# Regrouping the RMS-norm statistics of the first projection into three chains, with the first transposed casts moved earlier

A Trainium2 kernel in raw Bass, reviewed for correctness before it was run.

## The reference

~~~python
import math
import jax
import jax.numpy as jnp
from jax import lax
import numpy as np
D_MODEL = 1024
BATCH = 1
SEQ = 2048
DEPTH = 2
CHUNK = 64
HEAD_DIM = 64
RMS_EPS = 1e-6
ATTN_SCALE = HEAD_DIM ** -0.5
A_HEADS = 4
A_V_DIM = 2 * HEAD_DIM
A_QK = A_HEADS * 2 * HEAD_DIM
A_WIDTH = A_HEADS * A_V_DIM
A_Q_BLOCK = 128
B_HEADS = 8
B_KV_HEADS = 2
B_GROUP = B_HEADS // B_KV_HEADS
B_WIDTH = B_HEADS * HEAD_DIM
B_KV = B_KV_HEADS * HEAD_DIM
WINDOW = 128
WINDOW_CHUNKS = WINDOW // CHUNK
T5_BUCKETS = 32
T5_MAX_DIST = 128
C_HEADS = 16
C_WIDTH = C_HEADS * HEAD_DIM
C_LEFT_CHUNKS = 8
C_BAND = (C_LEFT_CHUNKS + 1) * CHUNK
C_REL_CLIP = 128
EVEN_SIZES = (A_QK, A_QK, A_WIDTH, A_WIDTH, B_WIDTH, B_KV, B_KV, B_WIDTH)
EVEN_IN = 2 * A_QK + 2 * A_WIDTH + 2 * B_WIDTH + 2 * B_KV
EVEN_OUT = A_WIDTH + B_WIDTH
ODD_IN = 4 * C_WIDTH
N_EVEN = (DEPTH + 1) // 2
N_ODD = DEPTH // 2
kernel_name = 'chunk_causal_hybrid_diffattn_swa_chunkattn'
def rms_norm(x, g):
    xf = x.astype(jnp.float32)
    y = xf * lax.rsqrt(jnp.mean(xf * xf, axis=-1, keepdims=True) + RMS_EPS)
    return (y * g.astype(jnp.float32)).astype(x.dtype)
def t5_bucket(rel):
    nb = T5_BUCKETS // 2
    max_exact = nb // 2
    ret = jnp.where(rel > 0, nb, 0)
    n = jnp.abs(rel)
    nf = jnp.maximum(n, 1).astype(jnp.float32)
    large = max_exact + (jnp.log(nf / max_exact) / math.log(T5_MAX_DIST / max_exact)
                         * (nb - max_exact)).astype(jnp.int32)
    large = jnp.minimum(large, nb - 1)
    return ret + jnp.where(n < max_exact, n, large)
def diff_attention(q, k, v, bias_table, lam_p, subln_g, lam_init):
    bsz, seq = q.shape[0], q.shape[1]
    nblk = seq // A_Q_BLOCK
    q = q.transpose(0, 2, 3, 1, 4)
    k = k.transpose(0, 2, 3, 1, 4)
    v = v.transpose(0, 2, 1, 3)
    lp = lam_p.astype(jnp.float32)
    lam = jnp.exp(jnp.sum(lp[0] * lp[1])) - jnp.exp(jnp.sum(lp[2] * lp[3])) + lam_init
    qb = q.reshape(bsz, A_HEADS, 2, nblk, A_Q_BLOCK, HEAD_DIM).transpose(3, 0, 1, 2, 4, 5)
    kpos = jnp.arange(seq)
    def block(args):
        qi, i = args
        qpos = i * A_Q_BLOCK + jnp.arange(A_Q_BLOCK)
        rel = kpos[None, :] - qpos[:, None]
        bias = bias_table[t5_bucket(rel)].astype(jnp.float32).transpose(2, 0, 1)[:, None]
        allowed = (kpos[None, :] // CHUNK) <= (qpos[:, None] // CHUNK)
        s = jnp.einsum('bhmqd,bhmkd->bhmqk', qi, k,
                       preferred_element_type=jnp.float32) * ATTN_SCALE + bias
        p = jax.nn.softmax(jnp.where(allowed, s, -jnp.inf), axis=-1)
        attn = p[:, :, 0] - lam * p[:, :, 1]
        return jnp.einsum('bhqk,bhkd->bhqd', attn.astype(v.dtype), v)
    o = lax.map(block, (qb, jnp.arange(nblk)))
    o = o.transpose(1, 0, 3, 2, 4).reshape(bsz, seq, A_HEADS, A_V_DIM)
    o = rms_norm(o, subln_g) * (1.0 - lam_init)
    return o.reshape(bsz, seq, A_WIDTH)
def swa_sink_attention(q, k, v, bias_table, sinks):
    bsz, seq = q.shape[0], q.shape[1]
    nc = seq // CHUNK
    pad = (WINDOW_CHUNKS - 1) * CHUNK
    qc = q.reshape(bsz, nc, CHUNK, B_KV_HEADS, B_GROUP, HEAD_DIM)
    def band(t):
        tp = jnp.pad(t, ((0, 0), (pad, 0), (0, 0), (0, 0))).reshape(
            bsz, nc + WINDOW_CHUNKS - 1, CHUNK, B_KV_HEADS, HEAD_DIM)
        return jnp.concatenate([tp[:, j:j + nc] for j in range(WINDOW_CHUNKS)], axis=2)
    kb, vb = band(k), band(v)
    koff = jnp.arange(WINDOW) - pad
    rel = koff[None, :] - jnp.arange(CHUNK)[:, None]
    bias = bias_table[t5_bucket(rel)].astype(jnp.float32).transpose(2, 0, 1).reshape(
        B_KV_HEADS, B_GROUP, 1, CHUNK, WINDOW)
    valid = (jnp.arange(nc)[:, None] * CHUNK + koff[None, :]) >= 0
    s = jnp.einsum('bcqhgd,bckhd->bhgcqk', qc, kb,
                   preferred_element_type=jnp.float32) * ATTN_SCALE + bias
    s = jnp.where(valid[:, None, :], s, -jnp.inf)
    sink = jnp.broadcast_to(sinks.astype(jnp.float32).reshape(1, B_KV_HEADS, B_GROUP, 1, 1, 1),
                            s.shape[:-1] + (1,))
    p = jax.nn.softmax(jnp.concatenate([s, sink], axis=-1), axis=-1)[..., :WINDOW]
    o = jnp.einsum('bhgcqk,bckhd->bcqhgd', p.astype(v.dtype), vb)
    return o.reshape(bsz, seq, B_WIDTH)
def chunk_attention(q, k, v, rel_table):
    bsz, seq = q.shape[0], q.shape[1]
    nc = seq // CHUNK
    pad = C_LEFT_CHUNKS * CHUNK
    qc = q.reshape(bsz, nc, CHUNK, C_HEADS, HEAD_DIM).transpose(1, 0, 3, 2, 4)
    kp = jnp.pad(k, ((0, 0), (pad, 0), (0, 0), (0, 0))).transpose(0, 2, 1, 3)
    vp = jnp.pad(v, ((0, 0), (pad, 0), (0, 0), (0, 0))).transpose(0, 2, 1, 3)
    koff = jnp.arange(C_BAND) - pad
    rel = jnp.clip(koff[None, :] - jnp.arange(CHUNK)[:, None], -C_REL_CLIP, C_REL_CLIP) + C_REL_CLIP
    bias = rel_table[:, rel].astype(jnp.float32)
    def one_chunk(args):
        qi, c = args
        start = c * CHUNK
        kb = lax.dynamic_slice_in_dim(kp, start, C_BAND, axis=2)
        vb = lax.dynamic_slice_in_dim(vp, start, C_BAND, axis=2)
        s = jnp.einsum('bhqd,bhkd->bhqk', qi, kb,
                       preferred_element_type=jnp.float32) * ATTN_SCALE + bias
        s = jnp.where((start + koff) >= 0, s, -jnp.inf)
        p = jax.nn.softmax(s, axis=-1)
        return jnp.einsum('bhqk,bhkd->bhqd', p.astype(vb.dtype), vb)
    o = lax.map(one_chunk, (qc, jnp.arange(nc)))
    return o.transpose(1, 0, 3, 2, 4).reshape(bsz, seq, C_WIDTH)
def setup_inputs(seed: int = 0) -> dict:
    key = jax.random.key(seed)
    ks = jax.random.split(key, 12)
    def nrm(k, shape, scale):
        return jax.random.normal(k, shape, jnp.float32) * scale
    return {
        'x': nrm(ks[0], (BATCH, SEQ, D_MODEL), 1.0),
        'norm_g': 1.0 + nrm(ks[1], (DEPTH, D_MODEL), 0.02),
        'final_g': 1.0 + nrm(ks[2], (D_MODEL,), 0.02),
        't5_table': nrm(ks[3], (T5_BUCKETS, A_HEADS + B_HEADS), 0.2),
        'w_in_even': nrm(ks[4], (N_EVEN, D_MODEL, EVEN_IN), D_MODEL ** -0.5),
        'w_out_even': nrm(ks[5], (N_EVEN, EVEN_OUT, D_MODEL), EVEN_OUT ** -0.5),
        'lam_params': nrm(ks[6], (N_EVEN, 4, HEAD_DIM), 0.1),
        'subln_g': 1.0 + nrm(ks[7], (N_EVEN, A_V_DIM), 0.02),
        'sinks': nrm(ks[8], (N_EVEN, B_HEADS), 0.5),
        'w_in_odd': nrm(ks[9], (N_ODD, D_MODEL, ODD_IN), D_MODEL ** -0.5),
        'w_out_odd': nrm(ks[10], (N_ODD, C_WIDTH, D_MODEL), C_WIDTH ** -0.5),
        'c_rel_bias': nrm(ks[11], (N_ODD, C_HEADS, 2 * C_REL_CLIP + 1), 0.2),
    }
def reference(x, norm_g, final_g, t5_table, w_in_even, w_out_even, lam_params,
              subln_g, sinks, w_in_odd, w_out_odd, c_rel_bias):
    bsz, seq = x.shape[0], x.shape[1]
    even_splits = np.cumsum(EVEN_SIZES)[:-1].tolist()
    for layer in range(DEPTH):
        i = layer // 2
        h = rms_norm(x, norm_g[layer])
        if layer % 2 == 0:
            u = h @ w_in_even[i]
            aq, ak, av, ag, bq, bk, bv, bg = jnp.split(u, even_splits, axis=-1)
            lam_init = 0.8 - 0.6 * math.exp(-0.3 * layer)
            a_out = diff_attention(
                aq.reshape(bsz, seq, A_HEADS, 2, HEAD_DIM),
                ak.reshape(bsz, seq, A_HEADS, 2, HEAD_DIM),
                av.reshape(bsz, seq, A_HEADS, A_V_DIM),
                t5_table[:, :A_HEADS], lam_params[i], subln_g[i], lam_init)
            b_out = swa_sink_attention(
                bq.reshape(bsz, seq, B_HEADS, HEAD_DIM),
                bk.reshape(bsz, seq, B_KV_HEADS, HEAD_DIM),
                bv.reshape(bsz, seq, B_KV_HEADS, HEAD_DIM),
                t5_table[:, A_HEADS:], sinks[i])
            mixed = jnp.concatenate([a_out * jax.nn.silu(ag), b_out * jax.nn.silu(bg)], axis=-1)
            y = mixed @ w_out_even[i]
        else:
            u = h @ w_in_odd[i]
            cq, ck, cv, cg = jnp.split(u, 4, axis=-1)
            c_out = chunk_attention(
                cq.reshape(bsz, seq, C_HEADS, HEAD_DIM),
                ck.reshape(bsz, seq, C_HEADS, HEAD_DIM),
                cv.reshape(bsz, seq, C_HEADS, HEAD_DIM),
                c_rel_bias[i])
            y = (c_out * jax.nn.silu(cg)) @ w_out_odd[i]
        x = x + y
    return rms_norm(x, final_g)
_drawn_inputs = setup_inputs
def setup_inputs(seed=0):
    import zlib
    import numpy as np
    out = dict(_drawn_inputs(seed))
    spreads = {}
    factors = {'norm_g': 4.019, 'final_g': 7.758, 'subln_g': 8.0, 'sinks': 64.0, 'c_rel_bias': 7.612}
    for name, (base, spread) in spreads.items():
        noise = np.random.default_rng([zlib.crc32(name.encode()), seed]).standard_normal(out[name].shape)
        drawn = base * np.exp(spread * noise) if base else spread * noise
        out[name] = jnp.asarray(drawn.astype(out[name].dtype))
    for name, factor in factors.items():
        out[name] = (out[name] * factor).astype(out[name].dtype)
    return out
~~~

## The kernel before

This version passed the check below.

Parts that the change does not touch are left out, as marked.

~~~python
from contextlib import ExitStack
import concourse.bass as bass
from concourse import mybir
F32 = mybir.dt.float32
F32R = mybir.dt.float32r
ALU = mybir.AluOpType
ACT = mybir.ActivationFunctionType
AX = mybir.AxisListType
P = 128
SEQ, D = 2048, 1024
KC = D // P
TILES = SEQ // P
BLK = 512
NBLK = SEQ // BLK
TPB = BLK // P
HD = 64
EPS = 1e-6
SCALE = HD ** -0.5
A_HEADS, B_HEADS, B_GROUP, C_HEADS = 4, 8, 4, 16
BUCKETS, MAX_DIST = 32, 128
CLIP = 128
LAM_INIT = 0.2
MASKED = 1.0e30
HIGHEST = 3.0e38
NEAR = 2 * P
REL = 383
ROW = 384
SLAB = 256
# ... lines 29 to 44 left out
def stand(eng, held):
    eng.sem_inc(held, 1)
def sharpen(nc, link, inv, mean, work):
    link(nc.vector.tensor_tensor(work, inv, inv, ALU.mult))
    link(nc.vector.tensor_tensor(work, work, mean, ALU.mult))
    link(nc.vector.tensor_scalar(work, work, -0.5, 1.5, ALU.mult, ALU.add))
    link(nc.vector.tensor_tensor(inv, inv, work, ALU.mult))
class Stage:
# ... lines 53 to 58 left out
    def sb(self, name, shape, dt=F32):
        return self.ctx.enter_context(self.nc.sbuf_tensor(f"{self.name}_{name}", shape, dt))
    def ps(self, name, shape):
        return self.ctx.enter_context(self.nc.psum_tensor(f"{self.name}_{name}", shape, F32))
    def sem(self, name):
        self.semaphores.append(self.ctx.enter_context(self.nc.semaphore(f"{self.name}_{name}")))
# ... lines 65 to 67 left out
def project(nc, before, name, keep, x_dram, g_dram, w_dram, w_loaded, blocks, slabs, scr, held, ahead, src=None, ready=None):
    with ExitStack() as ctx:
        st = Stage(nc, ctx, name, before)
        norm = g_dram is not None
        HK, HT = KC // 2, BLK
        PASSES = SEQ // (2 * HT)
# ... lines 74 to 88 left out
        XS = 4
# ... lines 90 to 125 left out
        N = len(slabs)
        G = PASSES * N
        PAIRS = TPB
        PREP = TILES // PASSES if norm else 0
        QUADS = ((0, 0), (1, 1), (1, 0), (0, 1))
# ... lines 131 to 134 left out
        LENT, LAID = (4, 5), (6, 7)
        ORDER = (A11, S2, S1, A12, A22, S3, S4)
        LAST, NEXT = N - 1, N
        SUMS, DS = (4 * PAIRS, 0) if norm else (3 * PAIRS, PAIRS)
# ... lines 139 to 172 left out
        STEPS = [(0, o) for o in range(6)] + [(1, A11), (0, S4)] + [(1, o) for o in range(1, 7)]
# ... lines 174 to 183 left out
                return rows_of(acc[(4 * LAST + side) % 6])
            if late == 0 and o in (S2, A12, A22):
                return rows_of(acc[(4 * LAST + 4 + side) % 6])
            return turned[side]
        def sum_of(q, o):
            if norm:
                return 2 * q + (1 if o == S1 else 2) if o in (S1, S2) else (2 if o == S3 else 3) * PAIRS + q + 1
            return (S2, S3, S4).index(o) * PAIRS + q + 1
        def rows_of(bank):
            return bank[:, :].rearrange("p (c t) -> p c t", t=P)
        def tokens_of(q):
            return slice(q % PAIRS * P, (q % PAIRS + 1) * P)
        def pair_cols(q):
            return slice(q, q + TPB + 1, TPB)
        def block_of(n):
            e, quad = divmod(n, 4)
            p, s = divmod(e, N)
            rows, cols = QUADS[quad]
            return blocks[2 * slabs[s] + cols], p * 2 * HT + rows * HT
        kinds = [block_of(n)[0][0] for n in range(4 * G)]
        seconds = [sum(k != "v" for k in kinds[:n]) for n in range(4 * G + 1)]
        vs = [n for n in range(4 * G) if kinds[n] == "v"]
        v_index = {n: i for i, n in enumerate(vs)}
        V = len(vs) // PASSES
        TAKEN = (2, 4, 5, 6)
        MADE = (1, 4, 5, 6, 8, 10, 11)
        MADE_SUMS = (0, 2, 1, 0, 3, 4, 0)
# ... lines 211 to 222 left out
        def _(pool):
            st.clear_before(pool)
            def load_weights(e):
                first = slabs[e % N] * SLAB
                pool.dma_start(raw[e % 2], w_v[:, :, first:first + SLAB]).then_inc(w_loaded[e % 2], 16)
            def low(e, k):
                pool.wait_ge(w_cast, 7 * e + k + 1)
                nc.gpsimd.tensor_tensor(w_lo[:, k, :, :], w_source(e, k), w_hi[:, k, :, :].bitcast(F32), ALU.subtract).then_inc(w_made, 1)
# ... lines 231 to 255 left out
            def head_first(q):
                a11, a12, a21, a22 = (cube(half) for half in halves_of(q))
                pool.wait_ge(xn_done, 2 * q + 1)
                nc.gpsimd.tensor_tensor(operand_of(q, S1), a21, a22, ALU.add).then_inc(pool_sums, 1)
            def head_second(q):
                a11, a12, a21, a22 = (cube(half) for half in halves_of(q))
# ... lines 262 to 268 left out
            def head_third(q):
                a11, a12, a21, a22 = (cube(half) for half in halves_of(q))
                if q >= 2:
                    pool.wait_ge(x_turned, turn_at(q - 2, A11) + 1)
                    pool.wait_ge(pool_sums, sum_of(q - 2, S3))
                nc.gpsimd.tensor_tensor(operand_of(q, S3), a11, a21, ALU.subtract).then_inc(pool_sums, 1)
# ... lines 275 to 429 left out
        @block.scalar
        def _(act):
            def square(b, t, junk):
                arrived(act, b)
                place = x_buf[b[1] % XS] if isinstance(b, tuple) else tile_at(b)
                nc.scalar.activation(junk, place, ACT.Square, accum_out=ssq[:, t:t + 1]).then_inc(sq_done, 1)
            early_junk = acc_ps[:, 0:2, :].rearrange("p a b -> p (a b)")
            late_junk = f_all[:, 2:4, :].rearrange("p a n -> p (a n)")
            def square_first(q):
                square(2 * q, tile_of(2 * q), early_junk)
            def square_second(q):
                square(2 * q + 1, tile_of(2 * q + 1), acc_ps[:, 2:4, :].rearrange("p a b -> p (a b)"))
            def root_pair(q):
                act.wait_ge(mean_done, q + 1)
                nc.scalar.activation(root[:, pair_cols(q)], mean[:, pair_cols(q)], ACT.Sqrt).then_inc(root_done, 1)
            def high(q, o):
                if q >= PAIRS:
                    act.wait_ge(mm_done, 7 * LAST + o + 1)
                act.wait_ge(x_turned, turn_at(q, o) + 1)
                nc.scalar.activation(a_hi[o][:, :, tokens_of(q)], bank_of(q, o)[:, :, :], ACT.Copy).then_inc(cast, 1)
            def high_early(o):
                high(PAIRS, o)
                high(PAIRS + 1, o)
            def high_late(o):
                high(PAIRS + 2, o)
                high(PAIRS + 3, o)
            def cast_weights(e, k):
                if e >= G:
# ... lines 458 to 464 left out
            def leave(n):
# ... lines 466 to 477 left out
                act.wait_ge(taken, taken_at(n))
                if kind == "qk":
                    nc.scalar.activation(hi_out[:, buf, :], full_out[:, buf, :], ACT.Copy, scale=factor).then_inc(act_done, 1)
                else:
                    nc.scalar.activation(lo_out[:, buf, :].bitcast(F32), full_out[:, buf, :], ACT.Sigmoid).then_inc(act_done, 1)
            def high_head(o):
                for q in range(PAIRS):
                    high(q, o)
            if norm:
                for q in range(PAIRS):
                    square_first(q)
                    square_second(q)
                    root_pair(q)
                cast_weights(0, 0)
            else:
                cast_weights(0, 0)
            high_head(A11)
            cast_weights(0, 1)
            cast_weights(0, 2)
            high_head(S2)
            act.wait_ge(mm_done, 1)
            nc.scalar.activation(first_sum[:, :], acc[0][:, :], ACT.Copy).then_inc(copied, 1)
            high_head(S1)
            cast_weights(0, 3)
            high_head(A12)
            cast_weights(0, 4)
            high_head(A22)
            leave(0)
            high_head(S3)
            cast_weights(0, 5)
            cast_weights(0, 6)
            high_head(S4)
            leave(1)
            for k in range(3):
# ... lines 512 to 516 left out
            for e in range(1, G):
# ... lines 518 to 524 left out
                if last:
                    high_early(A11)
                cast_weights(e + 1, 0)
                if following:
                    high_late(S1)
                if e >= 1 and kinds[4 * e - 1] == "v":
                    leave(4 * e - 1)
                if last:
                    high_early(S2)
                cast_weights(e + 1, 1)
                if last:
                    high_early(S1)
                if following:
                    high_late(A12)
                cast_weights(e + 1, 2)
                if p == 0 and norm and 2 <= s <= PREP + 1:
                    t = 2 * TPB + s - 2
                    act.wait_ge(mean_done, PAIRS + s - 1)
                    nc.scalar.activation(root[:, t:t + 1], mean[:, t:t + 1], ACT.Sqrt).then_inc(root_done, 1)
                if last:
                    high_early(A12)
                if following:
                    high_late(S3)
                if not turns[0]:
                    leave(4 * e)
                cast_weights(e + 1, 3)
                if last:
                    high_early(S3)
                if following:
                    high_late(A22)
# ... lines 555 to 559 left out
                if last:
                    high_early(A22)
                    high_late(A11)
                if following:
                    high_late(S4)
# ... lines 565 to 581 left out
                        act.wait_ge(x_turned, 7 * PAIRS)
                    square(("prep", s - 1), t, late_junk)
                if norm and p == 1 and s == 1:
                    act.wait_ge(dots_set, 1)
                    nc.scalar.activation(edots, dots, ACT.Exp).then_inc(exps_set, 1)
        @block.vector
        def _(dve):
            links = [0]
            def link(ins):
                links[0] += 1
                ins.then_inc(inv_done, 1)
                dve.wait_ge(inv_done, links[0])
            def invert(cols):
                link(nc.vector.reciprocal(inv[:, cols], root[:, cols]))
                sharpen(nc, link, inv[:, cols], mean[:, cols], root[:, cols])
            def mean_of(cols):
                nc.vector.tensor_scalar(mean[:, cols], ssq[:, cols], 1.0 / D, EPS, ALU.mult, ALU.add).then_inc(mean_done, 1)
            def scale(x, t):
                nc.vector.scalar_tensor_tensor(out=x, in0=x, scalar=inv[:, t:t + 1], in1=g_sb[:, :], op0=ALU.mult, op1=ALU.mult).then_inc(xn_done, 1)
            def mean_pair(q):
                dve.wait_ge(sq_done, 2 * q + 2)
                mean_of(pair_cols(q))
            def invert_pair(q):
                dve.wait_ge(root_done, q + 1)
                invert(pair_cols(q))
            def scale_one(b):
                if b == 0:
                    dve.wait_ge(g_loaded, 16)
                scale(tile_at(b), tile_of(b))
            def low(q, o):
                dve.wait_ge(cast, turn_at(q, o) + 1)
                nc.vector.tensor_tensor(a_lo[o][:, :, tokens_of(q)], bank_of(q, o)[:, :, :], a_hi[o][:, :, tokens_of(q)].bitcast(F32), ALU.subtract).then_inc(split, 1)
            def low_early(o):
                low(PAIRS, o)
                low(PAIRS + 1, o)
            def low_late(o):
                low(PAIRS + 2, o)
                low(PAIRS + 3, o)
            def first_sum_of(q):
                a11, a12, a21, a22 = (cube(half) for half in halves_of(q))
                arrived(dve, 2 * q)
                nc.vector.tensor_tensor(operand_of(q, S1), a21, a22, ALU.add).then_inc(dve_sums, 1)
            def early_first_sums():
                dve.wait_ge(x_turned, 7 * PAIRS)
                if norm:
                    dve.wait_ge(sq_done, 2 * PAIRS + PREP)
                for side in range(2):
                    q = PAIRS + side
                    a11, a12, a21, a22 = (cube(half) for half in halves_of(q))
                    arrived(dve, 2 * q)
                    arrived(dve, 2 * q + 1)
                    nc.vector.tensor_tensor(operand_of(q, S1), a21, a22, ALU.add).then_inc(dve_sums, 1)
            def early_second_sums():
                for side in range(2):
# ... lines 636 to 650 left out
            def late_sums():
                for side in range(2):
# ... lines 653 to 657 left out
                    dve.wait_ge(dve_sums, DS + 3 + side)
                    nc.vector.tensor_tensor(operand_of(q, S1), a21, a22, ALU.add).then_inc(dve_sums, 1)
                for side in range(2):
                    q = PAIRS + 2 + side
# ... lines 662 to 695 left out
            def fill_last():
                nc.vector.tensor_copy(row_c[:, 0:CLIP - 1], tab_c[:, 0:1].to_broadcast([C_HEADS, CLIP - 1]))
                chained(nc.vector.tensor_copy(row_c[:, CLIP - 1:REL], tab_c[:, 0:REL - CLIP + 1]))
                far = BUCKETS // 2 - 1
                nc.vector.tensor_scalar(row_a, row_a, tab_a[:, far:far + 1], -1.0, ALU.subtract, ALU.mult).then_inc(rows_set, 1)
                nc.vector.tensor_scalar(row_b, row_b, -1.0, None, ALU.mult).then_inc(rows_set, 1)
                nc.vector.tensor_scalar(row_c, row_c, tab_c[:, 0:1], -1.0, ALU.subtract, ALU.mult).then_inc(rows_set, 1)
                chained(nc.vector.tensor_scalar(keep["sink"][:, :], keep["sink"][:, :], -1.0, None, ALU.mult))
                nc.vector.tensor_scalar(keep["sub_g"][:, :], sub_g, 1.0 - LAM_INIT, None, ALU.mult)
                dve.wait_ge(exps_set, 1)
                chained(nc.vector.tensor_tensor(keep["nlam"][:, :], edots[:, 1:2], edots[:, 0:1], ALU.subtract))
                chained(nc.vector.tensor_scalar(keep["nlam"][:, :], keep["nlam"][:, :], -LAM_INIT, None, ALU.add))
            def room(n):
                if n < 2:
# ... lines 710 to 714 left out
            def second(n):
                (kind, factor, dest, at), first = block_of(n)
                buf = n % 2
                if kind == "v":
                    return
                dve.wait_ge(act_done, n + 1)
                if kind == "qk":
                    nc.vector.scalar_tensor_tensor(out=lo_out[:, buf, :], in0=full_out[:, buf, :], scalar=factor, in1=hi_out[:, buf, :].bitcast(F32),
                                                   op0=ALU.mult, op1=ALU.subtract).then_inc(dve_done, 1)
                else:
                    nc.vector.tensor_tensor(hi_out[:, buf, :].bitcast(F32), full_out[:, buf, :], lo_out[:, buf, :].bitcast(F32), ALU.mult).then_inc(dve_done, 1)
            def low_head(o):
                for q in range(PAIRS):
                    low(q, o)
            if norm:
                for q in range(PAIRS):
                    mean_pair(q)
                    invert_pair(q)
                    scale_one(2 * q)
                    scale_one(2 * q + 1)
                low_head(A11)
            else:
                for q in range(PAIRS):
                    first_sum_of(q)
                    low(q, A11)
            low_head(S2)
            low_head(S1)
            x, y, z, w = acc[0:4]
            dve.wait_ge(mm_done, 2)
            dve.wait_ge(copied, 1)
            nc.vector.tensor_tensor(near_sum[:, :], y[:, :], first_sum[:, :], ALU.add).then_inc(taken, 1)
            low_head(A12)
            low_head(A22)
            dve.wait_ge(mm_done, 4)
            nc.vector.tensor_copy(full_out[:, 0, :], x[:, :]).then_inc(taken, 1)
            low_head(S3)
            second(0)
            dve.wait_ge(mm_done, 5)
            nc.vector.tensor_tensor(far_sum[:, :], y[:, :], first_sum[:, :], ALU.add).then_inc(taken, 1)
            dve.wait_ge(taken, 3)
            nc.vector.tensor_tensor(full_out[:, 1, :], z[:, :], far_sum[:, :], ALU.add).then_inc(taken, 1)
            low_head(S4)
            second(1)
            for k in range(3):
                low_weights(k)
            dve.wait_ge(mm_done, 6)
            room(2)
            nc.vector.tensor_tensor(full_out[:, 0, :], w[:, :], far_sum[:, :], ALU.add).then_inc(taken, 1)
            second(2)
            for k in range(3, 7):
                low_weights(k)
            dve.wait_ge(mm_done, 7)
            room(3)
            nc.vector.tensor_tensor(full_out[:, 1, :], z[:, :], near_sum[:, :], ALU.add).then_inc(taken, 1)
            second(3)
            for e in range(1, G):
                p, s = divmod(e, N)
                x, y, z, w = (acc[(4 * e + i) % 6] for i in range(4))
                n = 4 * e
                last, following = e == LAST, e == NEXT
                if p == 0 and norm and 2 <= s <= PREP + 1:
                    t = 2 * TPB + s - 2
                    dve.wait_ge(sq_done, 2 * PAIRS + s - 1)
                    mean_of(slice(t, t + 1))
                if last:
                    low_early(A11)
                if following:
                    low_late(S1)
                dve.wait_ge(mm_done, 7 * e + 2)
                dve.wait_ge(copied, e + 1)
                if e >= 1:
                    dve.wait_ge(taken, 6 * e)
                nc.vector.tensor_tensor(near_sum[:, :], y[:, :], first_sum[:, :], ALU.add).then_inc(taken, 1)
                if last:
                    low_early(S2)
                    low_early(S1)
# ... lines 791 to 809 left out
                dve.wait_ge(mm_done, 7 * e + 5)
                nc.vector.tensor_tensor(far_sum[:, :], y[:, :], first_sum[:, :], ALU.add).then_inc(taken, 1)
                room(n + 1)
                dve.wait_ge(taken, 6 * e + 3)
                nc.vector.tensor_tensor(full_out[:, (n + 1) % 2, :], z[:, :], far_sum[:, :], ALU.add).then_inc(taken, 1)
                if last:
                    low_early(S3)
# ... lines 817 to 819 left out
                if last:
                    low_early(A22)
                    low_late(A11)
                if following:
                    low_late(S4)
                dve.wait_ge(mm_done, 7 * e + 6)
                room(n + 2)
                nc.vector.tensor_tensor(full_out[:, n % 2, :], w[:, :], far_sum[:, :], ALU.add).then_inc(taken, 1)
                if last:
                    late_sums()
                second(n + 2)
                dve.wait_ge(mm_done, 7 * e + 7)
                room(n + 3)
                nc.vector.tensor_tensor(full_out[:, (n + 1) % 2, :], z[:, :], near_sum[:, :], ALU.add).then_inc(taken, 1)
                if last:
                    low_early(S4)
                second(n + 3)
                if last:
                    low_late(S2)
                    late_third_sums()
                if p == 0 and norm and 2 <= s <= PREP + 1:
                    t = 2 * TPB + s - 2
                    dve.wait_ge(root_done, PAIRS + s - 1)
                    invert(slice(t, t + 1))
                    scale(x_buf[(s - 2) % XS], t)
                if norm and p == 1 and s == 1:
                    fill_first()
                    fill_row(row_a, tab_a, A_HEADS, 0)
                if norm and p == 1 and s == 2:
                    fill_row(row_a, tab_a, A_HEADS, 1)
                if norm and p == 1 and s in (3, 4):
                    fill_row(row_b, tab_b, B_HEADS, s - 3)
                if norm and p == 1 and s == 5:
                    fill_last()
        @block.tensor
        def _(pe):
# ... lines 856 to 874 left out
            def turn_early(o):
# ... lines 876 to 882 left out
                if o in (S1, A12, S3, A22):
                    pe.wait_ge(split, turn_at(PAIRS + 1, {S1: A11, A12: S2, S3: S1, A22: A12}[o]) + 1)
                if o == S4:
                    pe.wait_ge(taken, 6 * LAST + 3)
# ... lines 887 to 890 left out
            def turn_late(o):
                before_o = turn_at(PAIRS + 1, S3) if o == A11 else turn_at(PAIRS + 3, o - 1)
                pe.wait_ge(split, before_o + 1)
                if o in (A11, A12, A22):
                    pe.wait_ge(half_loaded[{A11: "a11", A12: "a12", A22: "a22"}[o]], 32)
                else:
                    pe.wait_ge(dve_sums, DS + 8 + {S1: 2, S2: 4, S3: 6, S4: 8}[o])
# ... lines 898 to 976 left out
class FirstAhead:
    LOADED = 16 * 6
    SPARED = 16 * 12
    def __init__(self, nc, ctx, scr, low):
        self.scr, self.low = scr, low
        self.loaded = ctx.enter_context(nc.semaphore("first_ahead"))
    def load(self, eng, part, row, rows, slots):
        cols = slice(0, BLK)
        source = self.scr[part][row:row + 2 * HD, cols].rearrange("(m p) t -> p m t", p=HD)
        eng.dma_start(self.low[rows, slots, cols].bitcast(F32), source).then_inc(self.loaded, 16)
    def keys(self, eng):
        for part, rows in (("qh", slice(0, HD)), ("ql", slice(HD, P))):
# ... lines 989 to 995 left out
class BandAhead:
    COLS = 3 * NEAR
    LOADED = 16 * 4
    def __init__(self, nc, ctx, scr, whole):
        self.scr, self.whole = scr, whole
        self.loaded = ctx.enter_context(nc.semaphore("band_ahead"))
# ... lines 1002 to 1010 left out
def diff_attn(nc, before, keep, scr, ssq, share, after, ahead):
    with ExitStack() as ctx:
# ... lines 1013 to 1019 left out
        PART = 2 * BLK
# ... lines 1021 to 1025 left out
        SLOTS = 2 * TPB
# ... lines 1027 to 1034 left out
        RING = 2
        TURN = 2 * TPB
# ... lines 1037 to 1045 left out
        LOADS = 13
        steps = [(h, i) for h in range(A_HEADS) for i in range(TILES)]
        G = len(steps)
# ... lines 1049 to 1195 left out
        def _(dve):
            links = [0]
            def link(ins):
                links[0] += 1
                ins.then_inc(chain, 1)
                dve.wait_ge(chain, links[0])
            def maxima(g, m):
# ... lines 1203 to 1207 left out
                if len(parts[g, m]) > 1:
# ... lines 1209 to 1211 left out
                    nc.vector.tensor_tensor_reduce(out=to[:, at * P:(at + tiles) * P], in0=logits[n % RING][:, 0:tiles * P], in1=zeros[:, 0:tiles * P],
                                                   scale=1.0, scalar=HIGHEST, op0=ALU.add, op1=ALU.min, accum_out=start).then_inc(moved, 1)
                    dve.wait_ge(moved, n + 1)
                n, at, tiles = parts[g, m][-1]
                dve.wait_ge(qk_done, n + 1)
                nc.vector.tensor_tensor_reduce(out=to[:, at * P:(at + tiles) * P], in0=logits[n % RING][:, 0:tiles * P], in1=bias[:, h, PART - tiles * P:PART],
                                               scale=1.0, scalar=start, op0=ALU.add, op1=ALU.min, accum_out=neg_max[:, j:j + 1]).then_inc(moved, 1)
            def difference(g):
                dve.wait_ge(exp_done, 2 * g + 2)
# ... lines 1221 to 1224 left out
                for n, at, tiles in diffs[g]:
                    cols = slice(at * P, (at + tiles) * P)
                    nc.vector.scalar_tensor_tensor(out=prob[0][g % 3][:, cols], in0=prob[1][g % 2][:, cols], scalar=ratio[:, 0:1],
                                                   in1=prob[0][g % 3][:, cols], op0=ALU.mult, op1=ALU.add).then_inc(diff_done, 1)
            def output(g):
                dve.wait_ge(pv_done, g + 1)
                if g >= SLOTS:
                    dve.wait_ge(sq_done, g - SLOTS + 1)
                    dve.wait_ge(out_turned, (g - SLOTS) // TPB + 1)
                nc.vector.tensor_scalar(out[:, g % SLOTS, :], o_ps[g % 2][:, :], inv_sum[:, g % 8, 0:1], None, ALU.mult).then_inc(out_done, 1)
            for g in range(G + 3):
                if g == 0:
# ... lines 1237 to 1248 left out
        def _(act):
# ... lines 1250 to 1269 left out
            def squares(g):
                h, i = steps[g]
                act.wait_ge(out_done, g + 1)
                if g >= 1:
                    act.wait_ge(sq_done, g)
                nc.scalar.activation(square[:, :], out[:, g % SLOTS, :], ACT.Square, accum_out=ssq[:, h, i:i + 1]).then_inc(sq_done, 1)
            act.dma_start(bias[:, 0:1, PART - NEAR:PART], skewed(scr["skew_a"], 0, 1)).then_inc(bias_loaded, 16)
            act.dma_start(v_sb[0][:, 0:TPB, :], scr["v0_a"][0:BLK, 0:P].rearrange("(t p) c -> p t c", p=P)).then_inc(head_loaded[0][0], 16)
# ... lines 1278 to 1294 left out
class SmallReady:
    def __init__(self, nc, ctx, keep, scr, share):
        self.nc, self.keep, self.scr, self.share = nc, keep, scr, share
        self.v_flat = ctx.enter_context(nc.sbuf_tensor("ready_v", [P, SEQ], F32))
        self.v_sb = self.v_flat[:, :].rearrange("p (h t d) -> p h t d", h=2, d=HD)
        self.bias = ctx.enter_context(nc.sbuf_tensor("ready_bias", [P, B_HEADS, NEAR], F32))
        self.loaded, self.keys_loaded, self.bias_loaded, self.masked = (
            ctx.enter_context(nc.semaphore(f"ready_{x}")) for x in ("loaded", "keys_loaded", "bias_loaded", "masked"))
# ... lines 1303 to 1327 left out
class SecondReady:
    def __init__(self, nc, ctx, w_dram, w_loaded):
        self.x = ctx.enter_context(nc.sbuf_tensor("ready_x", [P, 2, D], F32, side="right"))
        self.w = ctx.enter_context(nc.sbuf_tensor("ready_w", [P, KC * SLAB], F32, side="right"))
        self.x_loaded = [ctx.enter_context(nc.semaphore(f"ready_x{i}")) for i in range(4)]
# ... lines 1333 to 1338 left out
class OutputReady:
    def __init__(self, nc, ctx, name, scr, heads, blocks):
        def sb(what, shape):
            return ctx.enter_context(nc.sbuf_tensor(f"{name}_{what}", shape, F32, side="right"))
# ... lines 1343 to 1346 left out
        self.inverted, self.widened = (ctx.enter_context(nc.semaphore(f"{name}_{x}")) for x in ("inverted", "widened"))
        self.tile_loaded = [ctx.enter_context(nc.semaphore(f"{name}_tile_loaded{i}")) for i in range(TPB)]
        self.stored = [ctx.enter_context(nc.semaphore(f"{name}_stored{i}")) for i in range(TILES // TPB)]
# ... lines 1350 to 1360 left out
def band_attn(nc, before, name, keep, scr, heads, back, q_row, k_row, v_dram, skew, o_row, w_dram, w_loaded, w_hi, w_lo, post, share, ahead):
    with ExitStack() as ctx:
# ... lines 1363 to 1367 left out
        WIDE = (back + 1) * P
        MAIN = 4
# ... lines 1370 to 1375 left out
        END = BLK + NEAR
# ... lines 1377 to 1379 left out
        HALVES = 2
        HALF = SEQ // HALVES
        pair_loaded = [st.sems(f"pair_loaded{b}_", HALVES) for b in range(2)]
        FIRST = ((0, NEAR), (NEAR, 3 * NEAR), (3 * NEAR, SEQ))
# ... lines 1384 to 1391 left out
        W_PART = P
# ... lines 1393 to 1395 left out
        HP = heads // 2
        PAIRS = HP * TILES
        GROUP = 4
        STORES = TILES // GROUP
        LOADS = 4
# ... lines 1401 to 1572 left out
        def _(dve):
            def maximum(s, half):
# ... lines 1575 to 1582 left out
                nc.vector.tensor_tensor_reduce(out=prob[:, j, 0:n], in0=logits[half][:, END - n:END], in1=bias[:, b, WIDE - n:WIDE],
                                               scale=1.0, scalar=HIGHEST, op0=ALU.add, op1=ALU.min, accum_out=neg_max[:, j:j + 1]).then_inc(max_done, 1)
            def main_leaves(s):
                dve.wait_ge(pair_turned, s + 1)
# ... lines 1587 to 1597 left out
            dve.wait_ge(exp_done, 2 * PAIRS)
            nc.vector.reciprocal(post.inv_sums[:, :, :], sums[:, :, :]).then_inc(post.inverted, 1)
        @block.scalar
        def _(act):
# ... lines 1602 to 1630 left out
def small_attn(nc, before, keep, scr, w_dram, w_loaded, w_hi, w_lo, post, share, ready, ssq, rms):
    with ExitStack() as ctx:
# ... lines 1633 to 1636 left out
        TWO = 2
# ... lines 1638 to 1643 left out
        W_PART = P
# ... lines 1645 to 1648 left out
        HALVES = 2
        HALF = SEQ // HALVES
# ... lines 1651 to 1658 left out
        HP = B_HEADS // 2
        PER = TILES // TWO
        N = HP * PER
        STORES = TILES // TPB
        LOADS = 2
# ... lines 1664 to 1768 left out
        def _(dve):
            links = [0]
            def link(ins):
                links[0] += 1
                ins.then_inc(rms_done, 1)
                dve.wait_ge(rms_done, links[0])
            nc.vector.tensor_scalar(mean[:, :, :], ssq[:, :, :], 1.0 / P, EPS, ALU.mult, ALU.add).then_inc(mean_done, 1)
            def maxima(n):
                hp = n // PER
# ... lines 1778 to 1780 left out
                for j, i in tiles_of(n):
                    for half in range(2):
                        h, cols = 2 * hp + half, width(i) * P
                        nc.vector.tensor_tensor_reduce(out=prob[:, n % 2, j, half, 0:cols], in0=logits[n % 2][half][:, (j + 1) * NEAR - cols:(j + 1) * NEAR],
                                                       in1=bias[:, h, NEAR - cols:NEAR], scale=1.0, scalar=keep["sink"][:, h:h + 1],
                                                       op0=ALU.add, op1=ALU.min, accum_out=neg_max[:, h, i:i + 1]).then_inc(max_done, 1)
            def leaves(n):
                dve.wait_ge(turned_done, n + 1)
# ... lines 1789 to 1793 left out
            for n in range(N + 1):
# ... lines 1795 to 1799 left out
                if n >= 1:
                    leaves(n - 1)
            dve.wait_ge(root_done, 1)
            link(nc.vector.reciprocal(rms[:, :, :], root[:, :, :]))
            sharpen(nc, link, rms[:, :, :], mean[:, :, :], root[:, :, :])
            dve.wait_ge(exp_done, 2 * TWO * N)
            dve.wait_ge(sink_done, 1)
            nc.vector.tensor_tensor(sums[:, :, :], sums[:, :, :], sink_exp[:, :, :], ALU.add).then_inc(summed, 1)
            dve.wait_ge(summed, 1)
            nc.vector.reciprocal(post.inv_sums[:, :, :], sums[:, :, :]).then_inc(post.inverted, 1)
        @block.scalar
        def _(act):
# ... lines 1812 to 1825 left out
            for n in range(N + 2):
                if n < N:
                    exponentials(n)
                if n == N:
                    act.wait_ge(sink_less, 1)
                    nc.scalar.activation(sink_exp[:, :, :], sink_exp[:, :, :], ACT.Exp).then_inc(sink_done, 1)
                    act.wait_ge(mean_done, 1)
                    nc.scalar.activation(root[:, :, :], mean[:, :, :], ACT.Sqrt).then_inc(root_done, 1)
                if n >= 2 and n % 2 == 1:
                    output_leaves(n // 2 - 1)
        return st
def output(nc, before, name, keep, scr, x_dram, w_hi, w_lo, y_dram, norm_dram, gain_dram, post, rms=None, after=None):
    with ExitStack() as ctx:
# ... lines 1839 to 1903 left out
        def _(act):
# ... lines 1905 to 1910 left out
            for t in range(TILES):
# ... lines 1912 to 1914 left out
                if t >= 1:
                    act.wait_ge(sq_done, t)
                nc.scalar.activation(junk[:, :], y_sb[:, t % 2, :], ACT.Square, accum_out=ssq[:, t:t + 1]).then_inc(sq_done, 1)
                act.wait_ge(mean_done, t + 1)
                nc.scalar.activation(root[:, t:t + 1], mean[:, t:t + 1], ACT.Sqrt).then_inc(root_done, 1)
        @block.vector
        def _(dve):
            links = [0]
            def link(ins):
                links[0] += 1
                ins.then_inc(inv_done, 1)
                dve.wait_ge(inv_done, links[0])
            def split(t):
# ... lines 1928 to 1934 left out
                nc.vector.tensor_tensor(gated[:, :, :].rearrange("p c (r t) -> p c r t", t=HD), g_sb[b % 2][:, :, tokens].rearrange("p c (r t) -> p c r t", t=HD),
                                        spread_tokens, ALU.mult).then_inc(scaled, 1)
                dve.wait_ge(scaled, t + 1)
                nc.vector.tensor_tensor(mix[:, :, :], o_sb[b % 2][:, :, tokens], gated[:, :, :], ALU.mult).then_inc(mixed, 1)
                dve.wait_ge(hi_done, t + 1)
                nc.vector.tensor_tensor(m_lo[:, t % 2, :, :], mix[:, :, :], m_hi[:, t % 2, :, :].bitcast(F32), ALU.subtract).then_inc(lo_done, 1)
            split(0)
            dve.wait_ge(gain_loaded, 16)
            for t in range(TILES):
# ... lines 1944 to 1950 left out
                for half in range(2):
                    u = 2 * t + half
                    dve.wait_ge(mm_done, u + 1)
                    cols = slice(half * BLK, (half + 1) * BLK)
                    nc.vector.tensor_tensor(y_sb[:, t % 2, cols], acc[u % 4][:, :], x_sb[:, t % 2, cols], ALU.add).then_inc(y_done, 1)
                dve.wait_ge(sq_done, t + 1)
                nc.vector.tensor_scalar(mean[:, t:t + 1], ssq[:, t:t + 1], 1.0 / D, EPS, ALU.mult, ALU.add).then_inc(mean_done, 1)
                dve.wait_ge(root_done, t + 1)
                link(nc.vector.reciprocal(inv[:, t:t + 1], root[:, t:t + 1]))
                sharpen(nc, link, inv[:, t:t + 1], mean[:, t:t + 1], root[:, t:t + 1])
                nc.vector.scalar_tensor_tensor(out=n_sb[:, t % 2, :], in0=y_sb[:, t % 2, :], scalar=inv[:, t:t + 1],
                                               in1=gain[:, :], op0=ALU.mult, op1=ALU.mult).then_inc(normed, 1)
        @block.tensor
        def _(pe):
# ... lines 1965 to 1990 left out
A_W = A_HEADS * 2 * HD
BK_COL = 5 * A_W
B_KV = B_HEADS // B_GROUP * HD
BV_COL = BK_COL + B_KV
BG_COL = BV_COL + B_KV
C_W = C_HEADS * HD
def trunk(nc, src, out):
    scr = {name: nc.dram_tensor(f"scr_{name}", shape, dt, kind="Internal").ap() for name, shape, dt in (
# ... lines 1999 to 2002 left out
    with ExitStack() as ctx:
        keep = {name: ctx.enter_context(nc.sbuf_tensor(f"keep_{name}", shape, F32)) for name, shape in (
            ("ident", [P, P]), ("sink", [P, B_HEADS]), ("sub_g", [P, 1]), ("nlam", [P, 1]))}
        w_loaded = [ctx.enter_context(nc.semaphore(f"w_loaded{i}")) for i in range(6)]
        x, norm_g = src["x"][0], src["norm_g"]
        def out_weights(where, name):
            return [where.enter_context(nc.sbuf_tensor(f"{name}_{part}", [P, KC, D], F32R, side="right")) for part in ("hi", "lo")]
# ... lines 2010 to 2015 left out
        ssq, rms = (ctx.enter_context(nc.sbuf_tensor(name, [P, A_HEADS, TILES], F32)) for name in ("ssq_a", "rms_a"))
        with ExitStack() as later:
            with ExitStack() as both:
                low = both.enter_context(nc.sbuf_tensor("share0_low", [P, 6, SEQ], F32R))
# ... lines 2020 to 2023 left out
                with ExitStack() as near:
# ... lines 2025 to 2029 left out
                    high = mid.enter_context(nc.sbuf_tensor("share0_high", [P, 2, SEQ], F32R, side="right"))
# ... lines 2031 to 2035 left out
            whole = ctx.enter_context(nc.sbuf_tensor("share1", [P, 8, SEQ], F32R))
# ... lines 2037 to 2045 left out
NAMES = ("x", "norm_g", "final_g", "t5_table", "w_in_even", "w_out_even", "lam_params",
         "subln_g", "sinks", "w_in_odd", "w_out_odd", "c_rel_bias")
def kernel(**inputs):
# ... lines 2049 to 2053 left out
    src = {name: nc.dram_tensor(f"in_{name}", arrays[f"in_{name}"].shape, F32, kind="ExternalInput").ap() for name in NAMES}
    out = nc.dram_tensor("out", (1, SEQ, D), F32, kind="ExternalOutput").ap()
# ... lines 2056 to 2059 left out
~~~

## The change

At the head of the normalising projection, the mean, square root, reciprocal and refinement ran once for each of four tile pairs. The change runs them in three chains: pairs 0 and 1 alone, then pairs 2 and 3 together through a `[P, 2, 2]` view of the tables, which removes one latency-bound sequence of small operations. ScalarE and VectorE also begin the A11 split of pair 0 before the last chain ends, so TensorE's transposes drain earlier. Later waits on `mean_done` and `root_done` count from `CHAINS` instead of `PAIRS`.

~~~diff
--- before.py
+++ after.py
@@ -192,10 +192,12 @@
         def rows_of(bank):
             return bank[:, :].rearrange("p (c t) -> p c t", t=P)
         def tokens_of(q):
             return slice(q % PAIRS * P, (q % PAIRS + 1) * P)
-        def pair_cols(q):
-            return slice(q, q + TPB + 1, TPB)
+        CHAINS = 3
+        def chain_cols(table, n):
+            pairs = slice(n, n + 1) if n < CHAINS - 1 else slice(n, PAIRS)
+            return table[:, 0:2 * TPB].rearrange("p (s q) -> p s q", s=2)[:, :, pairs]
         def block_of(n):
             e, quad = divmod(n, 4)
             p, s = divmod(e, N)
             rows, cols = QUADS[quad]
@@ -438,11 +440,11 @@
             def square_first(q):
                 square(2 * q, tile_of(2 * q), early_junk)
             def square_second(q):
                 square(2 * q + 1, tile_of(2 * q + 1), acc_ps[:, 2:4, :].rearrange("p a b -> p (a b)"))
-            def root_pair(q):
-                act.wait_ge(mean_done, q + 1)
-                nc.scalar.activation(root[:, pair_cols(q)], mean[:, pair_cols(q)], ACT.Sqrt).then_inc(root_done, 1)
+            def root_chain(n):
+                act.wait_ge(mean_done, n + 1)
+                nc.scalar.activation(chain_cols(root, n), chain_cols(mean, n), ACT.Sqrt).then_inc(root_done, 1)
             def high(q, o):
                 if q >= PAIRS:
                     act.wait_ge(mm_done, 7 * LAST + o + 1)
                 act.wait_ge(x_turned, turn_at(q, o) + 1)
@@ -486,13 +488,20 @@
             if norm:
                 for q in range(PAIRS):
                     square_first(q)
                     square_second(q)
-                    root_pair(q)
+                    if q < CHAINS - 1:
+                        root_chain(q)
+                    if q == PAIRS - 2:
+                        high(0, A11)
+                root_chain(CHAINS - 1)
+                high(1, A11)
                 cast_weights(0, 0)
+                high(2, A11)
+                high(3, A11)
             else:
                 cast_weights(0, 0)
-            high_head(A11)
+                high_head(A11)
             cast_weights(0, 1)
             cast_weights(0, 2)
             high_head(S2)
             act.wait_ge(mm_done, 1)
@@ -538,9 +547,9 @@
                     high_late(A12)
                 cast_weights(e + 1, 2)
                 if p == 0 and norm and 2 <= s <= PREP + 1:
                     t = 2 * TPB + s - 2
-                    act.wait_ge(mean_done, PAIRS + s - 1)
+                    act.wait_ge(mean_done, CHAINS + s - 1)
                     nc.scalar.activation(root[:, t:t + 1], mean[:, t:t + 1], ACT.Sqrt).then_inc(root_done, 1)
                 if last:
                     high_early(A12)
                 if following:
@@ -590,21 +599,24 @@
             def link(ins):
                 links[0] += 1
                 ins.then_inc(inv_done, 1)
                 dve.wait_ge(inv_done, links[0])
-            def invert(cols):
-                link(nc.vector.reciprocal(inv[:, cols], root[:, cols]))
-                sharpen(nc, link, inv[:, cols], mean[:, cols], root[:, cols])
-            def mean_of(cols):
-                nc.vector.tensor_scalar(mean[:, cols], ssq[:, cols], 1.0 / D, EPS, ALU.mult, ALU.add).then_inc(mean_done, 1)
+            def invert(some):
+                link(nc.vector.reciprocal(some(inv), some(root)))
+                sharpen(nc, link, some(inv), some(mean), some(root))
+            def mean_of(some):
+                nc.vector.tensor_scalar(some(mean), some(ssq), 1.0 / D, EPS, ALU.mult, ALU.add).then_inc(mean_done, 1)
             def scale(x, t):
                 nc.vector.scalar_tensor_tensor(out=x, in0=x, scalar=inv[:, t:t + 1], in1=g_sb[:, :], op0=ALU.mult, op1=ALU.mult).then_inc(xn_done, 1)
-            def mean_pair(q):
-                dve.wait_ge(sq_done, 2 * q + 2)
-                mean_of(pair_cols(q))
-            def invert_pair(q):
-                dve.wait_ge(root_done, q + 1)
-                invert(pair_cols(q))
+            def scale_chain(n):
+                pairs = [n] if n < CHAINS - 1 else range(n, PAIRS)
+                dve.wait_ge(sq_done, 2 * pairs[-1] + 2)
+                mean_of(lambda table: chain_cols(table, n))
+                dve.wait_ge(root_done, n + 1)
+                invert(lambda table: chain_cols(table, n))
+                for q in pairs:
+                    scale_one(2 * q)
+                    scale_one(2 * q + 1)
             def scale_one(b):
                 if b == 0:
                     dve.wait_ge(g_loaded, 16)
                 scale(tile_at(b), tile_of(b))
@@ -726,14 +738,14 @@
             def low_head(o):
                 for q in range(PAIRS):
                     low(q, o)
             if norm:
-                for q in range(PAIRS):
-                    mean_pair(q)
-                    invert_pair(q)
-                    scale_one(2 * q)
-                    scale_one(2 * q + 1)
-                low_head(A11)
+                for n in range(CHAINS - 1):
+                    scale_chain(n)
+                low(0, A11)
+                scale_chain(CHAINS - 1)
+                for q in range(1, PAIRS):
+                    low(q, A11)
             else:
                 for q in range(PAIRS):
                     first_sum_of(q)
                     low(q, A11)
@@ -774,9 +786,9 @@
                 last, following = e == LAST, e == NEXT
                 if p == 0 and norm and 2 <= s <= PREP + 1:
                     t = 2 * TPB + s - 2
                     dve.wait_ge(sq_done, 2 * PAIRS + s - 1)
-                    mean_of(slice(t, t + 1))
+                    mean_of(lambda table: table[:, t:t + 1])
                 if last:
                     low_early(A11)
                 if following:
                     low_late(S1)
@@ -838,10 +850,10 @@
                     low_late(S2)
                     late_third_sums()
                 if p == 0 and norm and 2 <= s <= PREP + 1:
                     t = 2 * TPB + s - 2
-                    dve.wait_ge(root_done, PAIRS + s - 1)
-                    invert(slice(t, t + 1))
+                    dve.wait_ge(root_done, CHAINS + s - 1)
+                    invert(lambda table: table[:, t:t + 1])
                     scale(x_buf[(s - 2) % XS], t)
                 if norm and p == 1 and s == 1:
                     fill_first()
                     fill_row(row_a, tab_a, A_HEADS, 0)
~~~

## The check

The check is the build for the chip, then a run in the instruction-level simulator with its race detector on. The run must end, and the outputs must be finite and agree with the reference within bounds. The ways it can end:

A. it passes
B. a data race: two accesses to the same memory (SBUF, PSUM or DRAM) that nothing orders, a PSUM bank conflict among them
C. a semaphore race: a wait that different increments can meet, or an increment or clear that is not ordered with a wait and can change what the wait sees
D. deadlock or hang: instructions wait on each other for ever, whether the build finds the cycle, the simulator stops, or the run times out
E. NaN or inf turns up in an output or on the way
F. wrong values: finite, but they differ from the reference by more than the check allows
G. a read of memory that was never written or still holds another tile's data, or an access out of bounds
H. the build refuses the kernel: no space, an operand or instruction that the hardware rules do not allow, or a check of the builder such as low-precision accumulation
I. the chip stops the program with an error

## The review, before the run

**Statistics tables.** `chain_cols` views columns 0 to 7 as `(s q)` with s=2. Chain 0 is columns 0 and 4, chain 1 is 1 and 5, and chain 2 is 2, 3, 6 and 7. Those are the old `pair_cols` columns, and every operand of one instruction has the same shape. `wait_ge(sq_done, 2 * pairs[-1] + 2)` gives 2, 4 and 8, so no sum is read before it is written. In `invert`, `link` still orders each same-engine step and counts dynamically. Safe.

**Counts.** The head now raises `mean_done` and `root_done` to 3. The first later tile (s=2) waits for `CHAINS + s - 1` = 4 on both, and s=9 waits for 11 = 3 + 8. `sq_done` still counts tiles, so `2 * PAIRS + s - 1` is right unchanged. `xn_done` keeps its order of tiles 0 to 7. `cast` and `split` still rise in the order q = 0, 1, 2, 3.

**Deadlock.** ScalarE runs squares 0-1, root 0, squares 2-3, root 1, squares 4-5, `high(0, A11)`, squares 6-7, root 2, `high(1)`, weights, `high(2)`, `high(3)`. VectorE runs chains 0 and 1, `low(0)`, chain 2, then `low(1..3)`. `high(0)` needs a transpose that depends only on chain 0. `low(0)` needs `high(0)`. Chain 2 needs squares 6-7, which follow `high(0)`. There is no cycle, even if the transposes rotate over only two banks.

**Matmul into the junk banks.** The squares dump their output in `acc_ps` banks 0 to 3, which the first products later use. The first product needs `cast_weights(0, 0)`, which still follows all squares on ScalarE. Pair 0's A11 transpose could already overlap later squares in the passing version, so its bank should not be one of these.

**Junk against junk (least trust).** `square_first` always writes `early_junk` (banks 0-1) and `square_second` always writes banks 2-3. Nothing inside `square` waits for the previous write to that place; `arrived` appears to concern only the input tile.

In the old loop `root_pair(q)` supplied the order. `mean_done >= q + 1` comes from VectorE after `sq_done >= 2q + 2`, so both squares of pair q had completed before those of pair q+1 started. The separate junk for the second square covers the one place within a pair where no such wait stands.

The new loop keeps that wait only under `if q < CHAINS - 1`. Traced by trip:
- q=0 to q=1: `mean_done >= 1` implies squares 1-2 complete.
- q=1 to q=2: `mean_done >= 2` implies squares 3-4 complete.
- q=2 to q=3: only `high(0, A11)` stands between. It waits for `x_turned` of pair 0, which traces back through `xn_done` to chain 0, so it proves `sq_done >= 2`, not 5 or 6.

So `square_first(3)` writes banks 0-1 while `square_first(2)` is not known to be complete, and `square_second(3)` does the same on banks 2-3. The intervening `high` has its own `then_inc`, but ScalarE waits on no semaphore that proves it complete.

The values are discarded, so numerics do not suffer, but it is an unordered write after write. Program order on ScalarE or VectorE is not treated as order elsewhere in this kernel. `squares` in `diff_attn` has `act.wait_ge(sq_done, g)` before reusing `square`. In the loop over `e`, `near_sum` is rewritten only after `dve.wait_ge(taken, 6 * e)`. The Trainium skill's page "VectorE: DVE Perf Modes" also says that back-to-back issue does not fence a same-engine dependency. A `wait_ge(sq_done, 2 * q)` before the squares of pair 3, or fresh junk, would close it.

**Numerics, build, memory.** The arithmetic per column is the same. The small 3-D views are legal and no allocation changes.

The remaining doubt is whether the detector exempts two in-order ScalarE writes.

A 0.19, B 0.72, C 0.01, D 0.03, E 0.005, F 0.015, G 0.01, H 0.015, I 0.005

Forecast: B.

## The result

The version failed with a data race.

~~~text
RaceCondition: Single-core race (core 0)
WRITE(p0_acc) without proper synchronization with prior op WRITE(p0_acc) which is Activation instruction #7, but this WRITE is only synchronized with Activation instructions through #5.
Prior Instruction I-1210 : ACT Activation wait:S[p0_lent_loaded]>=32 out=[dt.float32@p0_acc_set:[[3072, 128], [1, 1024]], dt.float32@p0_ssq_set+6:[[16, 128], [1, 1]]] in=[dt.float32@p0_w_raw1_set:[[2048, 128], [1, 1024]], 0, 1, 0] func=ActivationFunctionType.Square  update:S[p0_sq_done]++1
Current Instruction I-1216 : ACT Activation wait:S[p0_laid_loaded]>=32 out=[dt.float32@p0_acc_set:[[3072, 128], [1, 1024]], dt.float32@p0_ssq_set+7:[[16, 128], [1, 1]]] in=[dt.float32@p0_hi_out_set:[[1024, 128], [1, 1024]], 0, 1, 0] func=ActivationFunctionType.Square  update:S[p0_sq_done]++1
~~~

## The repair

A later version passed the same check. Against the failing version:

~~~diff
--- before.py
+++ after.py
@@ -481,18 +481,20 @@
                 if kind == "qk":
                     nc.scalar.activation(hi_out[:, buf, :], full_out[:, buf, :], ACT.Copy, scale=factor).then_inc(act_done, 1)
                 else:
                     nc.scalar.activation(lo_out[:, buf, :].bitcast(F32), full_out[:, buf, :], ACT.Sigmoid).then_inc(act_done, 1)
             def high_head(o):
                 for q in range(PAIRS):
                     high(q, o)
             if norm:
                 for q in range(PAIRS):
+                    if q >= 1:
+                        act.wait_ge(sq_done, 2 * q)
                     square_first(q)
                     square_second(q)
                     if q < CHAINS - 1:
                         root_chain(q)
                     if q == PAIRS - 2:
                         high(0, A11)
                 root_chain(CHAINS - 1)
                 high(1, A11)
                 cast_weights(0, 0)
~~~

## Why

**The two instructions.** Both writes go to `p0_acc` at offset 0, 1024 fp32 per partition. That is `early_junk`, `acc_ps[:, 0:2, :]`, which only `square_first` uses. The sums go to `p0_ssq_set+6` and `+7`. `chain_cols` puts pair q in columns q and q + 4, so these are pair 2 and pair 3. The race is therefore between `square_first(2)` and `square_first(3)`.

**The numbers in the message.** The ScalarE head issues activations in this order, counted from 1:

- q=0: squares are #1 and #2, and `root_chain(0)` is #3.
- q=1: squares are #4 and #5, and `root_chain(1)` is #6.
- q=2: squares are #7 and #8, there is no root, and `high(0, A11)` is #9.
- q=3: squares are #10 and #11.

Prior op #7 is `square_first(2)`. Of the waits ScalarE has executed by then, the one that proves the most squares complete is `act.wait_ge(mean_done, n + 1)` with n=1. VectorE raises `mean_done` to 2 only after `dve.wait_ge(sq_done, 2 * pairs[-1] + 2)` with the value 4, so four squares are known to be complete. The fourth is #5, which is the "through #5" of the tool.

`high(0, A11)` adds nothing. It waits for `x_turned` of pair 0, which should lead back through `xn_done` to chain 0; the lines of the transposes are left out, but the count in the message agrees. Its own increment is on `cast`, and ScalarE waits on nothing that proves #7 complete.

**What the change took away.** In the earlier version `root_pair(q)` ran for every q, and its wait on `mean_done` proved both squares of pair q complete before pair q+1 began. That wait served the statistics, and it also protected the reused junk. `if q < CHAINS - 1: root_chain(q)` drops it after pair 2, while `square_first(3)` still writes the same two banks.

**The repair.** Two lines at the top of the loop, `if q >= 1:` and `act.wait_ge(sq_done, 2 * q)`, restore the order.

- At q=3 the wait is for 6. Only six squares have been issued by then, each adding one, so 6 can be reached only when #7 and #8 are complete.
- Both squares of pair 3 follow the wait in ScalarE's stream, so one wait also covers `square_second(3)` against `square_second(2)` on banks 2-3.
- At q=1 and q=2 the wait repeats what `root_chain` already proves. Only the q=3 trip is needed; a version guarded to that trip was not run.

This is a real ordering on completion, so it cures the race. It closes no cycle, because the squares it waits for are already issued ahead of it on the same engine.

The rest of the change has no part in the fault. `chain_cols`, the lambdas in `invert` and `mean_of`, the `CHAINS + s - 1` counts and the interleaved `low` calls stand unchanged in the passing version.

**Not settled.** The tool reported one pair only. The second overlap, on banks 2-3, follows from the code but was not reported. What the added wait costs in time is not shown.

## On a chip

Probably only the checker objects: what `square_first` writes into `early_junk` is discarded, the sums go to separate columns of `ssq`, and `root_chain(CHAINS - 1)` waits until all eight squares are done before `cast_weights(0, 0)`, so a late junk write should not reach the first product. This rests on the printed code, and on the first product needing those weights, whose lines are left out. No chip run is shown.

## The review in hindsight

The review named the exact pair, `square_first(2)` against `square_first(3)`, and forecast the right letter. The deciding step was to ask what ordered the reuse of `early_junk`, to find that `root_pair(q)` had done so as a side effect, and then to follow the waits trip by trip down to `mean_done >= 2`. That is the "through #5" of the tool. It also tested a wait that might have saved the code, the `x_turned` wait inside `high(0, A11)`, and traced it back only to chain 0. Its proposed `wait_ge(sq_done, 2 * q)` is the wait the repair uses.

One argument is stretched. It cites the VectorE page for any same-engine dependency, but the measurements there are of reads after writes, not of two ScalarE writes to one place. The kernel's own `act.wait_ge(sq_done, g)` before `square` is reused was the stronger support. It also bore directly on the doubt behind the 0.19 for a pass: that wait orders two in-order ScalarE writes in a version the detector accepted, though this does not show that the detector would refuse the code without it.

## What to carry to other kernels

When a change merges, skips or delays a step that waits on a semaphore, list every reuse of a buffer that followed that wait, including scratch whose contents nobody reads. For each reuse, work out the highest completion count that the remaining waits prove, and compare it with the last writer and with any reader since. Here the detector treated two ScalarE writes to one place as a race because no wait proved the first complete, and the instruction placed between them did not count as an order.
